# A change to a kernel

A Trainium2 kernel in Tile. Each change is traced through the code before it is run; then its result is given, and at the end why.

## The inputs

From the reference program:

~~~python
D_MODEL = 2048
BATCH = 1
SEQ = 512
DEPTH = 2
DEC_BATCH = 8
DEC_SEQ = 4
PAST_LEN = 2048
PAGE_SIZE = 128
N_ATTN_LAYERS = (DEPTH + 1) // 2
N_SSM_LAYERS = DEPTH // 2
N_HEADS = 16
N_KV_HEADS = 4
HEAD_DIM = 128
ATTN_WIDTH = N_HEADS * HEAD_DIM
KV_GROUP = N_HEADS // N_KV_HEADS
N_IDX_HEADS = 16
IDX_DIM = 64
TOPK_MAX = 256
Q_BLOCK = 128
ATTN_SPLITS = (ATTN_WIDTH, N_KV_HEADS * HEAD_DIM, N_KV_HEADS * HEAD_DIM, ATTN_WIDTH,
               N_IDX_HEADS * IDX_DIM, IDX_DIM, N_IDX_HEADS)
ATTN_IN_COLS = sum(ATTN_SPLITS)
NUM_BUCKETS = 32
MAX_EXACT = NUM_BUCKETS // 2
MAX_DISTANCE = 128
SSM_WIDTH = D_MODEL
SSM_GROUP = 16
SSM_GROUPS = SSM_WIDTH // SSM_GROUP
SSM_STATE = 64
SSM_BLOCK = 128
DT_MIN = 0.001
DT_MAX = 0.1
PLE_DIM = 256
RMS_EPS = 1e-6
kernel_name = "dsa_s5_hybrid_decode_step"
F32 = jnp.float32
~~~

The reference program's inputs, by name, type and shape:

~~~text
x_prompt: float32 [1, 512, 2048]
x_sample: float32 [8, 4, 2048]
cache_k: float32 [1, 160, 128, 4, 128]
cache_v: float32 [1, 160, 128, 4, 128]
cache_kidx: float32 [1, 160, 128, 64]
state_ssm_re: float32 [1, 8, 128, 64]
state_ssm_im: float32 [1, 8, 128, 64]
page_table: int32 [8, 16]
p_prompt: float32 [2, 1, 512, 256]
p_sample: float32 [2, 8, 4, 256]
norm_w: float32 [2, 2048]
final_norm_w: float32 [2048]
rel_bias: float32 [32, 16]
attn_w_in: float32 [1, 2048, 6224]
attn_w_out: float32 [1, 2048, 2048]
ssm_w_in: float32 [1, 2048, 4096]
ssm_lambda_re: float32 [1, 128, 64]
ssm_lambda_im: float32 [1, 128, 64]
ssm_log_dt: float32 [1, 128]
ssm_b_re: float32 [1, 128, 64, 16]
ssm_b_im: float32 [1, 128, 64, 16]
ssm_c_re: float32 [1, 128, 16, 64]
ssm_c_im: float32 [1, 128, 16, 64]
ssm_d: float32 [1, 2048]
ssm_w_glu: float32 [1, 2048, 2048]
ssm_b_glu: float32 [1, 2048]
ssm_w_out: float32 [1, 2048, 2048]
ple_norm_w: float32 [2, 2048]
ple_w_gate: float32 [2, 2048, 2048]
ple_w_proj: float32 [2, 256, 2048]
~~~

## The kernel

This version passes the check below. Parts that the changes do not touch are left out, as marked.

~~~python
import math
from contextlib import ExitStack, nullcontext
import numpy as np
import concourse.bass as bass
import concourse.tile as tile
from concourse import mybir
from concourse.bass import IndirectOffsetOnAxis, ds
from concourse._compat import with_exitstack
F32 = mybir.dt.float32
F32R = mybir.dt.float32r
BF16 = mybir.dt.bfloat16
I32 = mybir.dt.int32
AF = mybir.ActivationFunctionType
ALU = mybir.AluOpType
AX = mybir.AxisListType
PSUM = bass.MemoryType.PSUM
P = 128
D = 2048
KB = 16
SEQ = 512
NB = 8
TS = 4
T = 544
HT = 272
PAST = 2048
NPOOL = 160
NPG = 16
TOPK_P = 128
TOPK_S = 256
EPS = 1e-6
BIG = 1e30
INADM = -3.0e38
MARK = -3.4e38
QSC = 128 ** -0.5
LS = PAST + 32
def _lay_cols(a):
    k, n = a.shape
    return np.ascontiguousarray(a.reshape(k // P, P, n // P, P).transpose(2, 1, 0, 3))
def _perm1():
    order = []
    for kr in range(8):
        k = 7 - kr
        if k < 4:
            order += [SEQ + 4 * b + k for b in range(NB)]
        order += [8 * c + k for c in range(64)]
    return np.array(order)
# ... lines 47 to 86 left out
def lay_inputs(i):
# ... lines 88 to 92 left out
    out["x"] = x.T.reshape(KB, P, T)
    pp = np.stack([cat(f("p_prompt")[l], f("p_sample")[l], 256) for l in range(2)])
    pp[1] = pp[1][perm]
    out["p"] = pp.transpose(0, 2, 1).reshape(2, 2, P, T)
    out["ck"] = f("cache_k")[0].transpose(0, 3, 2, 1).reshape(NPOOL * P, 512)
    out["cv"] = f("cache_v")[0].reshape(NPOOL * P, 512)
    out["cki"] = f("cache_kidx")[0].transpose(0, 2, 1).reshape(NPOOL * 64, P)
    out["pt"] = f("page_table").reshape(1, NB * NPG)
    cols = lambda a: a.reshape(-1, KB, P).transpose(2, 1, 0)
    out["nw"] = np.concatenate([cols(f("norm_w")), cols(f("ple_norm_w")), cols(f("final_norm_w")),
                                cols(f("ssm_b_glu"))], axis=2)
    out["rb"] = f("rel_bias")
    w = f("attn_w_in")[0]
    out["wq"] = _lay_cols(w[:, :2048])
    out["wk"] = _lay_cols(w[:, 2048:2560])
    out["wv"] = _lay_cols(w[:, 2560:3072])
    out["wg"] = _lay_cols(w[:, 3072:5120])
    out["wqi"] = _lay_cols(w[:, 5120:6144])
    out["wki"] = w[:, 6144:6224].reshape(KB, P, 80).transpose(1, 0, 2)
    out["wo"] = _lay_cols(f("attn_w_out")[0])
    ws = f("ssm_w_in")[0]
    wu = ws[:, :2048].reshape(D, KB, 8, 16).transpose(0, 1, 3, 2).reshape(D, 2048)
    out["wu"] = _lay_cols(wu)
    out["wg1"] = _lay_cols(ws[:, 2048:])
    out["wglu"] = _lay_cols(f("ssm_w_glu")[0])
    out["wo1"] = _lay_cols(f("ssm_w_out")[0])
    out["wpg"] = np.stack([_lay_cols(f("ple_w_gate")[l]) for l in range(2)])
    out["wpp"] = f("ple_w_proj").reshape(2, 2, P, 4, 512).transpose(0, 3, 2, 1, 4)
    gpn = lambda a: a.reshape(64, 2, 64).transpose(1, 2, 0).reshape(P, 64)
    dupn = lambda a: np.concatenate([a.T, a.T], axis=0)
    both = lambda a: np.concatenate([gpn(a), dupn(a)], axis=1)
    ldt = np.broadcast_to(f("ssm_log_dt")[0][:, None], (P, 64))
    out["lam"] = np.stack([both(f("ssm_lambda_re")[0]), both(f("ssm_lambda_im")[0]), both(ldt)], axis=1)
    b_re, b_im = f("ssm_b_re")[0], f("ssm_b_im")[0]
    b1 = lambda a: a.reshape(64, 2, 64, 16).transpose(1, 2, 0, 3).reshape(P, 64, 16)
    out["b1"] = np.stack([b1(b_re), b1(b_im)], axis=1)
    bn = lambda a: a.transpose(1, 0, 2)
    out["b2"] = np.stack([np.concatenate([bn(b_re), bn(b_im)]), np.concatenate([bn(b_im), bn(b_re)])], axis=1)
    c_re, c_im = f("ssm_c_re")[0], f("ssm_c_im")[0]
    cn = lambda a: a.transpose(2, 0, 1)
    out["c2"] = np.stack([np.concatenate([cn(c_re), cn(c_im)]), np.concatenate([cn(c_im), cn(c_re)])], axis=1)
    dd = f("ssm_d")[0].reshape(32, 4, 16)
    d2 = np.zeros((4, 32, 32), np.float32)
    d2[:, :16, :] = dd.transpose(1, 2, 0)
    out["sd"] = d2.reshape(P, 32)
    h0 = lambda a: a[0].reshape(NB, 64, 2, 64).transpose(2, 3, 1, 0).reshape(P, 64, NB)
    out["h0"] = np.stack([h0(f("state_ssm_re")), h0(f("state_ssm_im"))], axis=1)
    out["c_a"], out["c_b"] = _consts()
    return {k: np.ascontiguousarray(v) for k, v in out.items()}
OUT_SHAPES = [(KB, P, T), (4, P, T), (4, P, T), (64, T), (2, P, 64), (2, P, 64, NB)]
def unlay_outputs(o):
    y, k, v, ki, sp, ss = o
    inv = np.empty(T, np.int64)
    inv[_perm1()] = np.arange(T)
    y = np.ascontiguousarray(y.reshape(D, T).T[inv])
    kv = lambda a: np.ascontiguousarray(a.transpose(2, 0, 1))
    k, v, ki = kv(k), kv(v), np.ascontiguousarray(ki.T)
    g = lambda a: np.ascontiguousarray(a.reshape(2, 64, 64).transpose(2, 0, 1).reshape(1, 1, P, 64))
    gs = lambda a: np.ascontiguousarray(a.reshape(2, 64, 64, NB).transpose(3, 2, 0, 1).reshape(1, NB, P, 64))
    return (y[:SEQ].reshape(1, SEQ, D), y[SEQ:].reshape(NB, TS, D),
            k[:SEQ].reshape(1, 1, SEQ, 4, P), v[:SEQ].reshape(1, 1, SEQ, 4, P), ki[:SEQ].reshape(1, 1, SEQ, 64),
            g(sp[0]), g(sp[1]),
            k[SEQ:].reshape(1, NB, TS, 4, P), v[SEQ:].reshape(1, NB, TS, 4, P), ki[SEQ:].reshape(1, NB, TS, 64),
            gs(ss[0]), gs(ss[1]))
@with_exitstack
def trunk(ctx: ExitStack, tc: tile.TileContext, a: dict, outs: list, upto: int = 99, dbg: dict = None):
    nc = tc.nc
    pe, act, dve, pool, sp = nc.tensor, nc.scalar, nc.vector, nc.gpsimd, nc.sync
    o_y, o_k, o_v, o_ki, o_sp, o_ss = outs
    dbg = dbg or {}
    def opn(st, name, bufs=1, side="left"):
        return st.enter_context(tc.tile_pool(name=name, bufs=bufs, side=side, reuse_waits="tile"))
    const = opn(ctx, "const")
    wp = opn(ctx, "wp", 3)
    xpool, tpool = [None], [None]
    plin = ctx.enter_context(tc.tile_pool(name="plin", bufs=2, space=PSUM))
    pps = ctx.enter_context(tc.tile_pool(name="pps", bufs=4, space=PSUM))
    def bank(name):
        return pps.tile([P, 512], F32, name=name, tag="ps")
    def lin2(name):
        return plin.tile([P, 2, 512], F32, name=name, tag="lin")
    def mm(out, lhsT, rhs, start, stop):
        pe.matmul(out, lhsT=lhsT, rhs=rhs, start=start, stop=stop)
    ca = const.tile([P, CA_N], F32, name="ca")
    sp.dma_start(ca, a["c_a"])
    ident = ca[:, CA_ID:CA_ID + P]
    nw = const.tile([P, KB, 6], F32, name="nw")
    sp.dma_start(nw, a["nw"])
    rstd = const.tile([P, T], F32, name="rstd")
    def halves(t):
        return t.rearrange("p (c n) -> p c n", c=2)
    rstd2 = halves(rstd)
    def new_x(pl=None):
        return ((pl or xpool[0]).tile([P, T], F32R, name="xh", tag="xh"),
                (pl or xpool[0]).tile([P, T], F32R, name="xl", tag="xl"))
    def split(x, src, wcol=None):
        xh, xl = x
        if wcol is None:
            act.activation(xh, src, AF.Copy)
            dve.tensor_tensor(xl, src, xh.bitcast(F32), op=ALU.subtract)
        else:
            act.activation(xh, src, AF.Copy, scale=wcol)
            dve.scalar_tensor_tensor(xl, src, wcol, xh.bitcast(F32), op0=ALU.mult, op1=ALU.subtract)
        return x
    def make_x(src, wcol=None, pl=None):
        return split(new_x(pl), src, wcol)
    lo_eng = [dve]
    def load_w(src, shape):
        n = shape[0] * shape[1]
        raw = wp.tile([P, 1024], F32, name="wraw", tag="wraw", bufs=2)
        hi = wp.tile([P, 1024], F32R, name="whi", tag="whi")
        lo = wp.tile([P, 1024], F32R, name="wlo", tag="wlo")
        sp.dma_start(raw[:, :n].rearrange("p (k m) -> p k m", k=shape[0]), src)
        act.activation(hi[:, :n], raw[:, :n], AF.Copy)
        lo_eng[0].tensor_tensor(lo[:, :n], raw[:, :n], hi[:, :n].bitcast(F32), op=ALU.subtract)
        return (hi[:, :n].rearrange("p (k m) -> p k m", k=shape[0]),
                lo[:, :n].rearrange("p (k m) -> p k m", k=shape[0]))
    def mm3(outs2, wh, wl, x, first, last):
        xh, xl = x
        for n, (w_, x_) in enumerate(((wh, xh), (wh, xl), (wl, xh))):
            for c in range(2):
                mm(outs2[c], w_, x_[:, c * HT:(c + 1) * HT], first and n == 0, last and n == 2)
    def linear(wsrc, X, nblk, evac, M=P, first=None):
        for m in range(nblk):
            ps = lin2("lin")
            for hf in range(2):
                wh, wl = first[hf] if first and m == 0 else load_w(wsrc(m, hf), (8, M))
                for k in range(8):
                    kk = hf * 8 + k
                    mm3([ps[:M, c, :HT] for c in range(2)], wh[:, k, :], wl[:, k, :], X[kk], kk == 0, kk == 15)
            evac(m, ps[:M, :, :HT])
            yield
    def wblk(w):
        return lambda m, hf: w[m][:, hf * 8:(hf + 1) * 8, :]
    def weave(main, side, n, drain=True):
        for i, _ in enumerate(main):
            for _ in range(n(i) if callable(n) else n):
                next(side, None)
        if drain:
            for _ in side:
                pass
    def run(gen):
        for _ in gen:
            pass
    def chain(*gens):
        for g in gens:
            yield from g
    def tmp(name):
        return tpool[0].tile([P, T], F32, name=name, tag="t")
    class Norm:
        def __init__(self, *accs):
            self.accs = accs
            self.seen = set()
        def add(self, src, which=0):
            acc, eng = self.accs[which], (dve, pool)[which]
            if which not in self.seen:
                self.seen.add(which)
                act.activation(acc, src, AF.Square)
            else:
                sq = tmp("sq")
                act.activation(sq, src, AF.Square)
                eng.tensor_tensor(acc, acc, sq, op=ALU.add)
        def rstd(self, out):
            var = self.accs[0]
            t = tmp("nr")
            for c in range(2):
                cc = slice(c * HT, (c + 1) * HT)
                ps = bank("nps")
                for i, acc in enumerate(self.accs):
                    mm(ps[:, :HT], ca[:, CA_ONE:CA_ONE + P], acc[:, cc], i == 0, i == len(self.accs) - 1)
                dve.tensor_scalar(var[:, cc], ps[:, :HT], EPS, None, op0=ALU.add)
                act.activation(out[:, cc], var[:, cc], AF.Sqrt)
                dve.reciprocal(out[:, cc], out[:, cc])
                dve.tensor_tensor(t[:, cc], out[:, cc], out[:, cc], op=ALU.mult)
                dve.tensor_tensor(t[:, cc], t[:, cc], var[:, cc], op=ALU.mult)
                dve.tensor_scalar(t[:, cc], t[:, cc], -0.5, 1.5, op0=ALU.mult, op1=ALU.add)
                dve.tensor_tensor(out[:, cc], out[:, cc], t[:, cc], op=ALU.mult)
            return out
    l0 = ctx.enter_context(ExitStack())
    up = opn(l0, "up", 17)
    def unit(name):
        return up.tile([P, T], F32, name=name, tag="u")
    dsg = tc.dram_tile([KB, P, T], F32, name="dsg")
    dh1 = tc.dram_tile([KB, P, T], F32, name="dh1")
    attn = l0.enter_context(ExitStack())
    ac = opn(attn, "ac")
    xs = ctx.enter_context(ExitStack())
    xpool[0] = opn(xs, "xp", 16, "right")
    st0 = attn.enter_context(ExitStack())
    tpool[0] = opn(st0, "tu", 3)
    ac2 = opn(st0, "ac2")
    nst = st0.enter_context(ExitStack())
    n0p = opn(nst, "n0p")
    wki = lambda m, hf: a["wki"][:, hf * 8:(hf + 1) * 8, :]
    first = [load_w(wki(0, hf), (8, 80)) for hf in range(2)]
    n0 = Norm(*[n0p.tile([P, T], F32, name=f"nacc{i}") for i in range(2)])
    X = []
    for k in range(KB):
        xu = unit("xin")
        (sp if k % 2 else act).dma_start(xu, a["x"][k])
        X.append(make_x(xu, nw[:, k, 0:1]))
        n0.add(xu, int(k % 3 == 2))
    n0.rstd(rstd)
    nst.close()
    negid = ac.tile([P, P], BF16, name="negid")
    dve.tensor_scalar(negid, ident, BIG, None, op0=ALU.mult)
    nsel = [ac.tile([P, 128 * (tt + 1)], BF16, name=f"nsel{tt}") for tt in range(4)]
    expd = ac.tile([P, 4, P], BF16, name="expd")
    nsel_s = ac.tile([P, LS], BF16, name="nsel_s")
    pti = ac.tile([P, NB * NPG], I32, name="pti")
    sp.dma_start(pti, bass.AP(tensor=a["pt"].tensor, offset=a["pt"].offset, ap=[[0, P], [1, NB * NPG]]))
    idk = ac.tile([P, NB * NPG], I32, name="idk")
    dve.tensor_scalar(idk, pti, 128.0, ca[:, CA_ROW:CA_ROW + 1], op0=ALU.mult, op1=ALU.add)
    idi = ac.tile([P, 4, NPG], I32, name="idi")
    for b2 in range(2):
        rows = slice(64 * b2, 64 * b2 + 64)
        dve.tensor_scalar(idi[rows], pti[rows].rearrange("p (r e j) -> p r e j", e=2, j=NPG)[:, :, b2], 64.0,
                          ca[rows, CA_ROW + 1:CA_ROW + 2], op0=ALU.mult, op1=ALU.add)
    dvec = tc.dram_tile([16, P, 384], F32, name="dvec")
    HS = P * 384
    kw = tmp("kw")
    kz = [ac2.tile([P, T], F32, name=f"kz{i}") for i in range(2)]
    cb = ac2.tile([P, CB_OH], F32, name="cb")
    sp.dma_start(cb, a["c_b"][:, :CB_OH])
    def tables():
        cbb = tmp("cbb")
        sp.dma_start(cbb[:, :512], a["c_b"][:, CB_EX:])
        dve.tensor_copy(expd, cbb[:, :512].rearrange("p (a b) -> p a b", a=4))
        cbb = tmp("cbb")
        sp.dma_start(cbb[:, :512], a["c_b"][:, CB_OH:CB_EX])
        dve.tensor_copy(nsel[0], cbb[:, 384:512])
        rb = ac2.tile([32, 16], F32, name="rb")
        sp.dma_start(rb, a["rb"])
        vps = bank("vps")
        mm(vps[:16, :384], rb, cbb[:32, :384], True, True)
        vec = tmp("vec")
        act.copy(vec[:16, :384], vps[:16, :384])
        sp.dma_start(dvec, vec[:16, None, :384].to_broadcast([16, P, 384]))
    pool.memset(kz[0][64:128], 0.0)
    pool.memset(kz[1][0:64], 0.0)
    def evac_ki(m, ps):
        dve.tensor_tensor(halves(kw[:80]), ps, rstd2[:80], op=ALU.mult)
        act.copy(kz[0][0:64], kw[0:64])
        sp.dma_start(kz[1][64:128], kw[0:64])
        sp.dma_start(o_ki, kw[0:64])
    run(linear(wki, X, 1, evac_ki, M=80, first=first))
    tables()
    qi = [unit(f"qi{m}") for m in range(8)]
    def evac_qi(m, ps):
        dve.tensor_tensor(halves(qi[m]), ps, rstd2, op=ALU.mult)
    prm = st0.enter_context(ExitStack())
    pq = opn(prm, "pq")
    ops = []
    W = 192
    cnt = [0]
    def pt_(name=None):
        cnt[0] += 1
        return pq.tile([P, W], F32, name=f"pq{cnt[0]}" if name is None else name)
    def tt(o, x, y, op):
        ops.append(lambda: dve.tensor_tensor(o, x, y, op=op))
        return o
    def tsc(o, x, s1, s2, op0, op1=None):
        if op1 is None:
            ops.append(lambda: dve.tensor_scalar(o, x, s1, None, op0=op0))
        else:
            ops.append(lambda: dve.tensor_scalar(o, x, s1, s2, op0=op0, op1=op1))
        return o
    MAGIC = 12582912.0
    M_, A_, S_ = ALU.mult, ALU.add, ALU.subtract
    ni = pq.tile([P, W], I32, name="ni")
    def horner(o, x, cs):
        tsc(o, x, cs[0], cs[1], M_, A_)
        for c in cs[2:]:
            tt(o, o, x, M_)
            tsc(o, o, c, None, A_)
        return o
    tn, tr, tq = pt_(), pt_(), pt_()
    def expf(o, x):
        tsc(o, x, -87.0, 88.0, ALU.max, ALU.min)
        tsc(tn, o, 1.0 / math.log(2.0), MAGIC, M_, A_)
        tsc(tn, tn, MAGIC, None, S_)
        tsc(tr, tn, -0.693359375, None, M_)
        tt(tr, tr, o, A_)
        tsc(tq, tn, 2.12194440e-4, None, M_)
        tt(tr, tr, tq, A_)
        horner(o, tr, [1.0 / math.factorial(n) for n in range(8, -1, -1)])
        tsc(tn, tn, 127.0, 8388608.0, A_, M_)
        ops.append(lambda: dve.tensor_copy(ni, tn))
        return tt(o, o, ni.bitcast(F32), M_)
    lam = pq.tile([P, 3, W], F32, name="lam")
# ... lines 383 to 402 left out
    for _ in range(2):
# ... lines 404 to 407 left out
    one = pq.tile([P, 2, W], F32, name="one")
    dve.memset(one[:, 0], 1.0)
    dve.memset(one[:, 1], 0.0)
    a1 = pq.tile([P, 2, W], F32, name="a1")
# ... lines 412 to 414 left out
    co = pq.tile([P, 2, W], F32, name="co")
# ... lines 416 to 433 left out
    def powers():
# ... lines 435 to 437 left out
        for n in range(2, 9):
            w = pq.tile([P, 2, W], F32, name="pw", bufs=3)
            dve.tensor_tensor(w[:, 0], p[:, 0], ar, op=M_)
            dve.tensor_tensor(tq, p[:, 1], ai, op=M_)
            dve.tensor_tensor(w[:, 0], w[:, 0], tq, op=S_)
            yield
            dve.tensor_tensor(w[:, 1], p[:, 0], ai, op=M_)
            dve.tensor_tensor(tq, p[:, 1], ar, op=M_)
            dve.tensor_tensor(w[:, 1], w[:, 1], tq, op=A_)
            sp.dma_start(dpw[:, :, n], w)
            if n in (4, 8):
                e3 = pq.tile([P, 3, 64], F32, name="e3")
# ... lines 450 to 452 left out
                sp.dma_start(dpa[n // 4 - 1], e3)
            yield
            p = w
    def param_ops():
        for op in ops:
            op()
            yield
        yield from powers()
    params = param_ops()
    weave(linear(wblk(a["wqi"]), X, 8, evac_qi), params, 24)
    prm.close()
    ks = st0
    vtok = ac.tile([P, 4, 512], F32, name="vtok")
    vnew = ac.tile([32, 512], F32, name="vnew")
    kT = [ac.tile([P, T], F32, name=f"kT{g}") for g in range(4)]
    qpad = ac.tile([P, NB, 4, 32], F32, name="qpad")
# ... lines 469 to 471 left out
    def prompt_scores():
        wtok, sc = [], []
        for tt in range(1, 4):
            wps = bank("wps")
            pe.transpose(wps[:, :80], kw[:80, tt * P:(tt + 1) * P], ident[:80, :80])
            w_ = ip.tile([P, 16], F32, name=f"wtok{tt}")
            act.activation(w_, wps[:, 64:80], AF.Copy, scale=1.0 / 32)
            wtok.append(w_)
        def scores(tt):
            S = P * (tt + 1)
            s = ip2.tile([P, 512], F32, name="sc")[:, :S]
            sc.append(s)
            for h in range(16):
                qps = bank("qps")
                mm(qps[:, :S], qi[h // 2][:, tt * P:(tt + 1) * P], kz[h % 2][:, :S], True, True)
                rl = ip2.tile([P, 512], F32, name="rl")
                act.activation(rl[:, :S], qps[:, :S], AF.Relu)
                wcol = wtok[tt - 1][:, h:h + 1]
                if h == 0:
                    dve.tensor_scalar(s[:, :S - P], rl[:, :S - P], wcol, None, op0=ALU.mult)
                    dve.scalar_tensor_tensor(s[:, S - P:], rl[:, S - P:S], wcol, cb[:, CB_M0:CB_M0 + P],
                                             op0=ALU.mult, op1=ALU.add)
                else:
                    dve.scalar_tensor_tensor(s, rl[:, :S], wcol, s, op0=ALU.mult, op1=ALU.add)
                if h % 2:
                    yield
        def select(tt):
            s = sc[tt - 1]
            for r in range(TOPK_P // 8):
                m8 = ip2.tile([P, 8], F32, name="m8")
                dve.max(m8, s)
                dve.match_replace(s, m8, s, MARK)
                if r % 2:
                    yield
            dve.tensor_scalar(nsel[tt], s, MARK, None, op0=ALU.is_gt)
        yield from chain(scores(1), scores(2), select(1), scores(3))
        yield "rest"
        yield from chain(select(2), select(3))
    def sample_scores():
        qbd = ip.tile([P, 4, P], F32, name="qbd")
        pool.memset(qbd, 0.0)
        qis = ip2.tile([P, 512], F32, name="rl")[:, :256].rearrange("p (m c) -> p m c", m=8)
        for m in range(8):
            pool.tensor_copy(qis[:, m, :], qi[m][:, SEQ:T])
        for h2 in range(2):
            sps = bank("sps")
            mm(sps[:, :256], cb[:, CB_S0 + h2 * P:CB_S0 + (h2 + 1) * P], qis.rearrange("p m c -> p (m c)"), True, True)
            sv = sps[:, :256].rearrange("p (m r e t) -> p r e m t", m=8, r=4, e=2)
            for b2 in range(2):
                rows = slice(64 * b2, 64 * b2 + 64)
                for pr in range(4):
                    act.copy(qbd[rows, pr, 64 * b2:64 * b2 + 64].rearrange("p (m e t) -> p e m t", m=8, e=2)[:, h2],
                             sv[rows, pr, b2])
        yield
        wps = bank("wps")
        mm(wps[:, :32], cb[:80, CB_REP:CB_REP + P], kw[:80, SEQ:T], True, True)
        wbd = ip.tile([P, 4, 32], F32, name="wbd")
        pool.memset(wbd, 0.0)
        dve.scalar_tensor_tensor(wbd[:, :, :8], wps[:, :32].rearrange("p (a b) -> p a b", a=4), 1.0 / 32,
                                 cb[:, None, CB_WM:CB_WM + 8].to_broadcast([P, 4, 8]), op0=ALU.mult, op1=ALU.mult)
        kn = ip.tile([P, 32], F32, name="kn")
        pool.tensor_tensor(kn, kz[0][:, SEQ:T], kz[1][:, SEQ:T], op=ALU.add)
        ssc = ip.tile([P, LS], F32, name="ssc")
        yield
        for c in range(5):
            n = 512 if c < 4 else 32
            acc = bank("sacc")
            for pr in range(4):
                if c < 4:
                    kt = ip2.tile([P, 512], F32, name="kit", bufs=2)
                    for j in range(4):
                        pool.indirect_dma_start(kt[:, j * P:(j + 1) * P], None, a["cki"],
                                                IndirectOffsetOnAxis(ap=idi[:, pr, 4 * c + j:4 * c + j + 1], axis=0))
                else:
                    kt = kn
                qps = bank("sqps")
                mm(qps[:, :n], qbd[:, pr, :], kt[:, :n], True, True)
                rl = ip2.tile([P, 512], F32, name="rl")
                act.activation(rl[:, :n], qps[:, :n], AF.Relu)
                mm(acc[32 * pr:32 * pr + 32, :n], wbd[:, pr, :], rl[:, :n], True, True)
                yield
            if c < 4:
                act.copy(ssc[:, c * 512:(c + 1) * 512], acc)
            else:
                dve.tensor_tensor(ssc[:, PAST:LS], acc[:, :32], cb[:, CB_SM:CB_SM + 32], op=ALU.add)
        for r in range(TOPK_S // 8):
            m8 = ip2.tile([P, 8], F32, name="m8")
            dve.max(m8, ssc)
            dve.match_replace(ssc, m8, ssc, MARK)
            yield
        dve.tensor_scalar(nsel_s, ssc, MARK, None, op0=ALU.is_gt)
    def evac_k(m, ps):
        dve.tensor_tensor(halves(kT[m]), ps, rstd2, op=ALU.mult)
        sp.dma_start(o_k[m], kT[m])
    def evac_v(m, ps):
        v = tmp("v")
        dve.tensor_tensor(halves(v), ps, rstd2, op=ALU.mult)
        sp.dma_start(o_v[m], v)
        tp = bank("vtp")
        for tt in range(4):
            pe.transpose(tp[:, tt * P:(tt + 1) * P], v[:, tt * P:(tt + 1) * P], ident)
        act.copy(vtok[:, :, m * P:(m + 1) * P], tp.rearrange("p (a b) -> p a b", a=4))
        tp = bank("vtp")
        pe.transpose(tp[:32, :P], v[:, SEQ:T], ident)
        act.copy(vnew[:, m * P:(m + 1) * P], tp[:32, :P])
    q = []
    def evac_q(h, ps):
        q.append(unit(f"q{h}"))
        dve.scalar_tensor_tensor(halves(q[h]), ps, -QSC, rstd2, op0=ALU.mult, op1=ALU.mult)
        g, r = h // 4, h % 4
        src = q[h][:, SEQ:T].rearrange("p (b e t) -> p e b t", e=2, t=4)
        dst = qpad.rearrange("p (b e) g (f t r) -> p e f g r b t", e=2, f=2, t=4)
        for e in range(2):
            pool.tensor_copy(dst[:, e, e, g, r], src[:, e])
    def idx():
        ps_, ss_ = prompt_scores(), sample_scores()
        for v in ps_:
            yield
            if v == "rest":
                break
        for _ in range(22):
            next(ss_)
            next(ps_, None)
            yield
        yield from ps_
        yield from ss_
    weave(chain(linear(wblk(a["wk"]), X, 4, evac_k), linear(wblk(a["wv"]), X, 4, evac_v),
                linear(wblk(a["wq"]), X, 16, evac_q)),
          idx(), 5)
    st0.close()
    st1 = attn.enter_context(ExitStack())
    sgo = opn(st1, "sgo")
    sgs = sgo.tile([P, KB, 32], F32, name="sgs")
    osamp = sgo.tile([P, KB, 32], F32, name="osamp")
    bS = sgo.tile([P, 256], F32, name="bS")
    bN = sgo.tile([P, 32], F32, name="bN")
# ... lines 608 to 625 left out
    def evac_gate(m, ps):
        g = tmp("g")
        dve.scalar_tensor_tensor(halves(g), ps, 0.5, rstd2, op0=ALU.mult, op1=ALU.mult)
        th = tmp("th")
        act.activation(th, g, AF.Tanh)
        dve.scalar_tensor_tensor(g, th, 1.0, g, op0=ALU.add, op1=ALU.mult)
        sp.dma_start(dsg[m], g)
        pool.tensor_copy(sgs[:, m, :], g[:, SEQ:T])
    paged = []
    def load_page(src, b, j, dst):
        col = b * NPG + j
        if j % 2 == 0:
            pool.indirect_dma_start(dst, None, src, IndirectOffsetOnAxis(ap=idk[:, col:col + 1], axis=0))
            return
        cm = tc.issue_after(paged[-8].ins) if len(paged) >= 8 else nullcontext()
        with cm:
            pg = sp.value_load(pti[0:1, col:col + 1], min_val=0, max_val=NPOOL - 1)
        paged.append(sp.dma_start(dst, src.rearrange("(n p) e -> n p e", p=P)[ds(pg, 1)].rearrange("o p e -> (o p) e")))
    def load_chunk(src, pr, c, name):
        tiles = []
        for b2 in range(2):
            t = kv(name)
            for j in range(2):
                load_page(src, 2 * pr + b2, 2 * c + j, t[:, j, :])
            tiles.append(t)
        return tiles
    def kv(name):
        return ap_.tile([P, 2, 512], F32, name=name, tag="kv", bufs=4)
    def pair(pr):
        L = ap_.tile([P, LS], F32, name="L", bufs=1)
        mx = ap_.tile([P, 8], F32, name="mx")
        nxt = load_chunk(a["ck"], pr, 0, "kt")
        for c in range(9):
            n = 256 if c < 8 else 32
            lp = bank("slp")
            cur = nxt
            if c < 7:
                nxt = load_chunk(a["ck"], pr, c + 1, "kt")
            for b2 in range(2):
                b = 2 * pr + b2
                kt = cur[b2]
                for g in range(4):
                    rhs = kt[:, :, g * P:(g + 1) * P] if c < 8 else kT[g][:, SEQ:T]
                    out = lp[32 * g:32 * g + 32, :n]
                    if c < 8:
                        out = out.rearrange("p (j s) -> p j s", j=2)
                    mm(out, qpad[:, b, g, :], rhs, b2 == 0, False)
            mm(lp[:, :n], expd[:, pr, :], nsel_s[:, c * 256:c * 256 + n], False, True)
            if c < 7:
                act.copy(L[:, c * 256:c * 256 + n], lp[:, :n])
            else:
                dve.tensor_tensor(L[:, c * 256:c * 256 + n], lp[:, :n], bS if c == 7 else bN, op=ALU.add)
            yield
        dve.tensor_reduce(mx[:, 0:1], L, axis=AX.X, op=ALU.min)
        act.activation(L, L, AF.Exp, bias=mx[:, 0:1], scale=-1.0, accum_out=mx[:, 2:3])
# ... lines 681 to 683 left out
        for c in range(9):
            tp = bank("stp")
            pt_ = ap_.tile([P, 2, P], F32, name="pt")
            if c < 8:
# ... lines 688 to 693 left out
                for b2 in range(2):
                    vt = cur[b2]
                    for j in range(2):
                        for g in range(4):
                            mm(av[b2][32 * g:32 * g + 32, :P], pt_[:, j, 32 * g:32 * g + 32],
                               vt[:, j, g * P:(g + 1) * P], c == 0 and j == 0, False)
            else:
                pe.transpose(tp[:32, :P], L[:, PAST:LS], ident)
                act.copy(pt_[:32, 0, :], tp[:32, :P])
                for b2 in range(2):
                    for g in range(4):
                        mm(av[b2][32 * g:32 * g + 32, :P], pt_[:32, 0, 32 * g:32 * g + 32],
                           vnew[:, g * P:(g + 1) * P], False, True)
            yield
        for b2 in range(2):
            ot = ap_.tile([P, 2, P], F32, name="pt")[:, 0]
# ... lines 710 to 713 left out
            act.copy(osamp.rearrange("p (g r) (b t) -> p b g r t", g=4, b=8)[:, 2 * pr + b2], src[:, b2])
        yield
    pairs = chain(*[pair(pr) for pr in range(4)])
    weave(linear(wblk(a["wg"]), X, 16, evac_gate), pairs, 4, drain=False)
    xs.close()
    st2 = ctx.enter_context(ExitStack())
    hp = opn(st2, "hp", 2, "right")
    bias = [hp.tile([P, 512], F32, name=f"bias{i}", bufs=1) for i in range(3)]
    for b in bias:
        pool.memset(b[:, :256], 0.0)
    def head(h):
# ... lines 725 to 728 left out
        sg = hp.tile([P, SEQ], F32, name="sg")
        sp.dma_start(sg, dsg[h][:, :SEQ])
        pT = hp.tile([P, 4, 512], F32, name="pT")
        st = hp.tile([P, 3, 4], F32, name="st")
        for tt in range(4):
            S = P * (tt + 1)
            if tt % 2 == 0:
                lp2 = lin2("lp")
            lp = lp2[:, tt % 2, :]
            mm(lp[:, :S], q[h][:, tt * P:(tt + 1) * P], kT[g][:, :S], True, False)
            mm(lp[:, :S], negid, nsel[tt], False, True)
            pr_ = hp.tile([P, 512], F32, name="pr", bufs=8)
            dve.tensor_tensor_reduce(pr_[:, :S], lp[:, :S], bh[:, 512 - S:], 1.0, 3.0e38, ALU.add, ALU.min,
# ... lines 742 to 750 left out
            if tt == 1:
                yield
        yield
        op = bank("op")
        for s in range(4):
# ... lines 756 to 772 left out
    XO = [make_x(q[h]) for h in range(16)]
# ... lines 774 to 778 left out
    pwr = pc.tile([P, 9, W], F32, name="pwr2")
    pwi = pc.tile([P, 9, W], F32, name="pwi2")
    co = pc.tile([P, 2, W], F32, name="co2")
# ... lines 782 to 788 left out
    sd = pc.tile([P, 32], F32, name="sd")
# ... lines 790 to 793 left out
    z16 = pc.tile([16, 112], F32, name="z16")
# ... lines 795 to 800 left out
    def ssm_matrices():
        kall = None
        for m in range(16):
            g4 = slice(4 * m, 4 * m + 4)
            b1 = pw.tile([P, 2, 4, 16], F32, name="b1")
            sp.dma_start(b1, a["b1"][:, :, g4])
            bb = pw.tile([P, 2, 4, 16], F32, name="bb")
            tb = pw.tile([P, 4, 16], F32, name="tb")
# ... lines 809 to 815 left out
            mt = pw.tile([P, 2, 4, P], F32, name="mt", bufs=1)
            tm = pw.tile([P, 4, P], F32, name="tm_", bufs=1)
# ... lines 818 to 829 left out
            mo = pw.tile([P, 2, 4, P], F32, name="mo", bufs=1)
# ... lines 831 to 838 left out
            b2 = pw.tile([P, 2, 8, 16], F32, name="b2")
            sp.dma_start(b2, a["b2"][:, :, g8])
            c2 = pw.tile([P, 2, 8, 16], F32, name="c2")
            sp.dma_start(c2, a["c2"][:, :, g8])
            b8 = pw.tile([P, 9, 16], F32, name="b8")
            t8 = pw.tile([P, 8, 16], F32, name="t8")
# ... lines 845 to 849 left out
            cat_ = pw.tile([P, 8, 9, 16], F32, name="cat", bufs=1)
            tct = pw.tile([P, 9, 16], F32, name="tct")
# ... lines 852 to 857 left out
            if m % 8 == 0:
                kall = pc.tile([P, 16, P], F32, name="kall")
            kp = bank("kp")
            for g in range(8):
                i, qq = g % 4, g // 4
                mm(kp[32 * i:32 * i + 32, qq * P:(qq + 1) * P],
                   b8.rearrange("p g j -> p (g j)")[:, 16 * g:16 * g + 32],
                   cat_[:, g, 0:8, :].rearrange("p k j -> p (k j)"), True, True)
            q0 = 2 * (m % 8)
            act.copy(kall[:, q0:q0 + 2, :], kp[:, :256].rearrange("p (q c) -> p q c", q=2))
# ... lines 868 to 870 left out
            if m % 8 == 7:
                for i in range(4):
                    for kr in range(8):
                        n = (kr + 1) * 16
                        off = (64 * (m // 8) + i) * P * P + kr * 2048 + (7 - kr) * 16
                        sp.dma_start(bass.AP(tensor=dT.tensor, offset=dT.offset + off,
                                             ap=[[P, 16], [4 * P * P, 16], [1, n]]),
                                     kall[32 * i:32 * i + 16, :, :n])
            yield
    n1 = Norm(tmp("nacc"))
    h1 = []
    def evac_o(m, ps):
        xu = unit("xr")
        sp.dma_start(xu, a["x"][m])
        dve.tensor_tensor(halves(xu), ps, halves(xu), op=ALU.add)
        n1.add(xu)
        h1.append(xu)
    matrices = ssm_matrices()
    weave(linear(wblk(a["wo"]), XO, 16, evac_o), matrices, 1, drain=False)
    if "h1" in dbg:
        for m in range(16):
            sp.dma_start(dbg["h1"][m], h1[m])
    if upto <= 1:
        return
    def ple(l, hin, ncol, emit, side=iter(())):
        nm = emit["norm"]
        Xh = [make_x(hin[k], nw[:, k, ncol:ncol + 1]) for k in range(KB)]
        pxs = ctx.enter_context(ExitStack())
        pxp = opn(pxs, "pxp", 2)
        px = []
        for k in range(2):
            pu = tmp("pu")
            sp.dma_start(pu, a["p"][l, k])
            px.append(make_x(pu, pl=pxp))
        r2 = halves(nm.rstd(tmp("rstd")))
        proj = [None]
        def evac(m, ps):
            if m % 4 == 0:
                proj[0] = load_w(a["wpp"][l, m // 4], (2, 512))
            wh, wl = proj[0]
            cs = slice((m % 4) * P, (m % 4 + 1) * P)
            pps_ = [bank("pp") for _ in range(2)]
            for k in range(2):
                mm3([t[:, :HT] for t in pps_], wh[:, k, cs], wl[:, k, cs], px[k], k == 0, k == 1)
            g = tmp("pg")
            dve.scalar_tensor_tensor(halves(g), ps, 0.5, r2, op0=ALU.mult, op1=ALU.mult)
            act.activation(g, g, AF.Tanh)
            for c in range(2):
                cc = slice(c * HT, (c + 1) * HT)
                dve.scalar_tensor_tensor(g[:, cc], g[:, cc], 1.0, pps_[c][:, :HT], op0=ALU.add, op1=ALU.mult)
            emit["out"](m, g, hin[m])
        weave(linear(wblk(a["wpg"][l]), Xh, 16, evac), side, 1)
        pxs.close()
    n2 = Norm(tmp("nacc"))
    h2 = []
    def out0(m, g, h):
        hn = unit("h2")
        hv = hn[:, 0:256].rearrange("p (k c) -> p k c", k=4)
        gv = g[:, :SEQ].rearrange("p (c k) -> p k c", k=8)
        iv = h[:, :SEQ].rearrange("p (c k) -> p k c", k=8)
        dve.scalar_tensor_tensor(hv, gv[:, 7:3:-1], 0.5, iv[:, 7:3:-1], op0=ALU.mult, op1=ALU.add)
        hv = hn[:, 256:544].rearrange("p (k c) -> p k c", k=4)
        dve.scalar_tensor_tensor(hv[:, :, 8:], gv[:, 3::-1], 0.5, iv[:, 3::-1], op0=ALU.mult, op1=ALU.add)
        gv = g[:, SEQ:].rearrange("p (b k) -> p k b", k=4)
        iv = h[:, SEQ:].rearrange("p (b k) -> p k b", k=4)
        dve.scalar_tensor_tensor(hv[:, :, :8], gv[:, 3::-1], 0.5, iv[:, 3::-1], op0=ALU.mult, op1=ALU.add)
        n2.add(hn)
        h2.append(hn)
        sp.dma_start(dh1[m], hn)
    ple(0, h1, 2, {"norm": n1, "out": out0}, matrices)
    pre.close()
    if "h2" in dbg:
        for m in range(16):
            sp.dma_start(dbg["h2"][m], h2[m])
    if upto <= 2:
        return
    X = [make_x(h2[k], nw[:, k, 1:2]) for k in range(KB)]
    ss = ctx.enter_context(ExitStack())
    n2.rstd(rstd)
    f0.close()
    l0.close()
    sc_ = opn(ss, "sc")
    tpool[0] = opn(ss, "tu3", 4)
    sw = opn(ss, "sw", 2)
    Hh = [sc_.tile([P, 2, 32, 73], F32, name=f"Hb{i}") for i in range(2)]
    h0c = sc_.tile([P, 2, 64, NB], F32, name="h0c")
    Sh = [sc_.tile([P, 2, 32, NB], F32, name=f"Ss{i}") for i in range(2)]
    sp.dma_start(h0c, a["h0"])
    for i in range(2):
        pool.tensor_copy(Hh[i][:, :, :, 0:8], h0c[:, :, 32 * i:32 * i + 32])
        pool.memset(Hh[i][:, :, :, 8:9], 0.0)
    A4, A8 = sc_.tile([P, 3, 64], F32, name="A4"), sc_.tile([P, 3, 64], F32, name="A8")
    sp.dma_start(A4, dpa[0])
    sp.dma_start(A8, dpa[1])
    dus = tc.dram_tile([KB, P, 8, 80], F32, name="dus")
    zt = sc_.tile([P, KB, 8], F32, name="zt")
    pool.memset(zt, 0.0)
    for kr in range(8):
        off = kr * 10240 + (72 if kr >= 4 else 0)
        sp.dma_start(bass.AP(tensor=dus.tensor, offset=dus.offset + off, ap=[[80, P], [P * 640, KB], [1, 8]]), zt)
    def evac_u(m, ps):
        u = tmp("u")
        dve.tensor_tensor(halves(u), ps, rstd2, op=ALU.mult)
        base = dus.offset + m * P * 640
        dst = lambda off, kr0, n: bass.AP(tensor=dus.tensor, offset=base + kr0 * 10240 + off,
                                          ap=[[80, P], [10240, 4], [1, n]])
        lo = u[:, 0:256].rearrange("p (k c) -> p k c", k=4)
        hi = u[:, 256:544].rearrange("p (k c) -> p k c", k=4)
        sp.dma_start(dst(8, 0, 64), lo)
        sp.dma_start(dst(0, 4, 72), hi)
        sp.dma_start(dst(72, 0, 8), hi[:, :, :8])
        uR = sw.tile([P, 8, 80], F32, name="uR")
        sp.dma_start(uR, dus[m])
        mi = sw.tile([P, 2, 4, P], F32, name="mi")
        sp.dma_start(mi, dmi[m])
        for ri in range(2):
            sb = bank("sb")
            for gp in range(4):
                for e in range(2):
                    mm(sb[64 * e:64 * e + 64, gp * 72:(gp + 1) * 72], mi[:, ri, gp, 64 * e:64 * e + 64],
                       uR[:, 2 * gp + e, 8:80], True, True)
            sv = sb[:, :288].rearrange("p (g c) -> p g c", g=4)
            mg = slice(4 * (m % 8), 4 * (m % 8) + 4)
            act.copy(Hh[m // 8][:, ri, mg, 9:73], sv[:, :, :64])
            act.copy(Sh[m // 8][:, ri, mg, :], sv[:, :, 64:72])
    dhs = tc.dram_tile([P, P, 72], F32, name="dhs")
    def scan(i):
        Hb, Ss = Hh[i], Sh[i]
        gs = slice(32 * i, 32 * i + 32)
        for c in range(9, 72):
            t1 = sw.tile([P, 2, 32], F32, name="t1")
            t2 = sw.tile([P, 2, 32], F32, name="t2")
            dve.tensor_tensor(t1, A8[:, 0:1, gs].to_broadcast([P, 2, 32]), Hb[:, :, :, c], op=ALU.mult)
            dve.tensor_tensor(t2, A8[:, 1:3, gs], Hb[:, ::-1, :, c], op=ALU.mult)
            dve.tensor_tensor(t1, t1, t2, op=ALU.add)
            dve.tensor_tensor(Hb[:, :, :, c + 1], Hb[:, :, :, c + 1], t1, op=ALU.add)
            yield
        for ri in range(2):
            for e in range(2):
                sp.dma_start(bass.AP(tensor=dhs.tensor, offset=dhs.offset + (64 * i + e) * P * 72 + ri * 64 * 72,
                                     ap=[[72, 64], [2 * P * 72, 32], [1, 72]]),
                             Hb[64 * e:64 * e + 64, ri, :, 0:72])
        fin = sc_.tile([P, 2, 32], F32, name=f"fin{i}")
        dve.tensor_copy(fin, Hb[:, :, :, 72])
        sp.dma_start(o_sp.rearrange("r p g -> p r g")[:, :, gs], fin)
        for ri in range(2):
            t1 = tmp("st1")[:, :256].rearrange("p (g b) -> p g b", b=NB)
            dve.tensor_tensor(t1, A4[:, 0, gs, None].to_broadcast([P, 32, NB]), h0c[:, ri, gs], op=ALU.mult)
            dve.tensor_tensor(Ss[:, ri], Ss[:, ri], t1, op=ALU.add)
            dve.tensor_tensor(t1, A4[:, 1 + ri, gs, None].to_broadcast([P, 32, NB]), h0c[:, 1 - ri, gs], op=ALU.mult)
            dve.tensor_tensor(Ss[:, ri], Ss[:, ri], t1, op=ALU.add)
        sp.dma_start(o_ss.rearrange("r p g b -> p r g b")[:, :, gs].rearrange("p r g b -> p r (g b)"),
                     Ss.rearrange("p r g b -> p r (g b)"))
        yield
    scan0, scan1 = scan(0), scan(1)
    weave(linear(wblk(a["wu"]), X, 16, evac_u), scan0, lambda i: 8 if i >= 7 else 0, drain=False)
    dy = tc.dram_tile([KB, P, T], F32, name="dy")
    def outputs(m):
        uR = sw.tile([P, 8, 80], F32, name="uR")
        sp.dma_start(uR, dus[m])
        hR = sw.tile([P, 8, 72], F32, name="hR")
        sp.dma_start(hR, dhs[8 * m:8 * m + 8].rearrange("g p c -> p g c"))
        tm = sw.tile([P, 8, P], F32, name="tm")
        sp.dma_start(tm, dT[8 * m:8 * m + 8].rearrange("g p c -> p g c"))
        cm = sw.tile([P, 8, P], F32, name="cm")
        sp.dma_start(cm, dca[m])
        yt = sw.tile([72, 8, P], F32, name="yt")
        for hf in range(2):
            yb = bank("yb")
            for gi in range(4):
                g = 4 * hf + gi
                mm(yb[:72, gi * P:(gi + 1) * P], uR[:, g, 0:72], tm[:, g, :], True, False)
                mm(yb[:72, gi * P:(gi + 1) * P], hR[:, g, :], cm[:, g, :], False, True)
            act.copy(yt.rearrange("p k (g j) -> p g k j", g=8)[:, 4 * hf:4 * hf + 4],
                     yb[:72, :].rearrange("p (g k j) -> p g k j", g=4, k=8))
        yu = tmp("yu")
        for part in range(2):
            tb = bank("ytp")
            for i in range(4):
                k = 7 - (4 * part + i)
                pe.transpose(tb[:, i * 72:(i + 1) * 72], yt[:, k, :], ident[:72, :72])
            tv = tb[:, :288].rearrange("p (k c) -> p k c", k=4)
            if part == 0:
                act.copy(yu[:, 0:256].rearrange("p (k c) -> p k c", k=4), tv[:, :, 8:])
            else:
                act.copy(yu[:, 256:544].rearrange("p (k c) -> p k c", k=4), tv)
        t = tmp("yg")
        act.activation(t, yu, AF.Square)
        dve.tensor_scalar(t, t, 0.044715, 1.0, op0=ALU.mult, op1=ALU.add)
        dve.tensor_tensor(t, t, yu, op=ALU.mult)
        act.activation(t, t, AF.Tanh, scale=math.sqrt(2.0 / math.pi))
        dve.scalar_tensor_tensor(yu, t, 1.0, yu, op0=ALU.add, op1=ALU.mult)
        sp.dma_start(dy[m], yu)
    def evac_g1(m, ps):
        g = tmp("g")
        dve.scalar_tensor_tensor(halves(g), ps, 0.5, rstd2, op0=ALU.mult, op1=ALU.mult)
        th = tmp("th")
        act.activation(th, g, AF.Tanh)
        dve.scalar_tensor_tensor(g, th, 1.0, g, op0=ALU.add, op1=ALU.mult)
        sp.dma_start(dsg[m], g)
    for i, _ in enumerate(linear(wblk(a["wg1"]), X, 16, evac_g1)):
        for _ in range(8):
            next(scan0, None) if i == 0 else next(scan1, None)
        if i == 0:
            run(scan0)
            for _ in range(8):
                next(scan1, None)
        if i >= 9:
            run(scan1)
        outputs(i)
    ss.close()
    l1 = ctx.enter_context(ExitStack())
    up = opn(l1, "up1", 17)
    tpool[0] = opn(l1, "tu4", 8)
    XY = []
    for k in range(KB):
        yu = tmp("yl")
        sp.dma_start(yu, dy[k])
        XY.append(make_x(yu))
    bh = const.tile([P, KB], F32, name="bh")
    dve.tensor_scalar(bh, nw[:, :, 5], 0.5, None, op0=ALU.mult)
    z = []
    def evac_glu(m, ps):
        sg = tmp("sgl")
        sp.dma_start(sg, dsg[m])
        yu = tmp("yl")
        sp.dma_start(yu, dy[m])
        u = unit("z")
        act.activation(halves(u), ps, AF.Tanh, bias=bh[:, m:m + 1], scale=0.25)
        dve.scalar_tensor_tensor(u, u, 1.0, yu, op0=ALU.add, op1=ALU.mult)
        dve.scalar_tensor_tensor(u, u, 0.25, sg, op0=ALU.mult, op1=ALU.mult)
        z.append(u)
    run(linear(wblk(a["wglu"]), XY, 16, evac_glu))
    XZ = [make_x(z[k]) for k in range(KB)]
    n3 = Norm(tmp("nacc"))
    h3 = []
    def evac_o1(m, ps):
        hu = unit("h3")
        sp.dma_start(hu, dh1[m])
        dve.tensor_tensor(halves(hu), ps, halves(hu), op=ALU.add)
        n3.add(hu)
        h3.append(hu)
    run(linear(wblk(a["wo1"]), XZ, 16, evac_o1))
    n4 = Norm(tmp("nacc"))
    h4 = []
    def out1(m, g, h):
        dve.scalar_tensor_tensor(h, g, 0.5, h, op0=ALU.mult, op1=ALU.add)
        n4.add(h)
        h4.append(h)
    ple(1, h3, 3, {"norm": n3, "out": out1})
    rf = n4.rstd(tmp("rstd"))
    for m in range(16):
        dve.scalar_tensor_tensor(h4[m], h4[m], nw[:, m, 4:5], rf, op0=ALU.mult, op1=ALU.mult)
        sp.dma_start(o_y[m], h4[m])
def kernel(**inputs):
    import concourse.bacc as _bacc
    from concourse.bass_utils import run_bass_kernel_spmd as _run
    nc = _bacc.Bacc("TRN2", target_bir_lowering=False, num_devices=1)
    arrays, args = {}, {}
    for name, v in lay_inputs(inputs).items():
        arrays[f"in_{name}_dram"] = v
        args[name] = nc.dram_tensor(f"in_{name}_dram", v.shape, mybir.dt.from_np(v.dtype), kind="ExternalInput").ap()
    outs = [nc.dram_tensor(f"out_{i}_dram", s, F32, kind="ExternalOutput").ap() for i, s in enumerate(OUT_SHAPES)]
    with tile.TileContext(nc) as tc:
        trunk(tc, args, outs)
    r = _run(nc, [arrays], core_ids=[0])
    return unlay_outputs([np.asarray(r.results[0][f"out_{i}_dram"]) for i in range(len(OUT_SHAPES))])
~~~

## The check

Each version is built for the chip and then run in the instruction-level simulator with its race detector on. The run must end, and the outputs must be finite and agree with the reference within bounds. A version can fail by a data race, a semaphore race, a deadlock, NaN or inf, wrong values, a read of memory that it has not written, or a refusal by the build. The simulator fills memory that was never written with NaN and refuses most reads of bytes that still belong to an earlier tile. Tile gives a tile its slot at its first write; tiles of one tag take their slots in the order in which the code first writes them, while other ready work may be reordered; a deadlock over slots is found when the kernel is built.

## Change 1, to the kernel above

~~~diff
--- before.py
+++ after.py
@@ -220,14 +220,19 @@
                 for k in range(8):
                     kk = hf * 8 + k
                     mm3([ps[:M, c, :HT] for c in range(2)], wh[:, k, :], wl[:, k, :], X[kk], kk == 0, kk == 15)
-            evac(m, ps[:M, :, :HT])
-            yield
+                    if kk == 15:
+                        evac(m, ps[:M, :, :HT])
+                    if kk % 4 == 3:
+                        yield
     def wblk(w):
         return lambda m, hf: w[m][:, hf * 8:(hf + 1) * 8, :]
-    def weave(main, side, n, drain=True):
+    def weave(main, side, rate, drain=True):
+        due = 0.0
         for i, _ in enumerate(main):
-            for _ in range(n(i) if callable(n) else n):
+            due += rate(i // 4) / 4 if callable(rate) else rate / 4
+            while due >= 1.0:
                 next(side, None)
+                due -= 1.0
         if drain:
             for _ in side:
                 pass
@@ -1069,6 +1074,9 @@
         dve.scalar_tensor_tensor(g, th, 1.0, g, op0=ALU.add, op1=ALU.mult)
         sp.dma_start(dsg[m], g)
     for i, _ in enumerate(linear(wblk(a["wg1"]), X, 16, evac_g1)):
+        if i % 4 != 3:
+            continue
+        i //= 4
         for _ in range(8):
             next(scan0, None) if i == 0 else next(scan1, None)
         if i == 0:
~~~

### Trace

1. The diff, hunk by hunk.
 - `linear`: `evac` moves inside the k loop under `kk == 15`, and the generator yields at kk = 3, 7, 11, 15, so four times per block. Touches the PSUM tag "lin" (2 tiles of 2 banks), the `whi`/`wlo` tags (3 slots each) and the `X` tiles.
 - `weave`: an accumulator `due` grows by a quarter of the rate on every yield. A callable rate gets `i // 4`. Touches every side generator: `params`, `idx()`, `pairs`, `matrices`, `scan0`.
 - The `wg1` loop: skips trips with `i % 4 != 3`, then divides `i` by 4. Touches `scan0`, `scan1` and `outputs(i)`.

2. `linear` by itself. Do the accumulation flags or the evacuation order change? In trip kk = 0 the first `mm3` starts both banks, in kk = 15 it stops them, and only then does `evac(m, ps[:M, :, :HT])` run. That is the order of the old code. kk = 15 occurs once per block (hf = 1, k = 7), so evac runs once. The yield with kk = 15 comes after the evac. The yields with kk = 3, 7 and 11 come while `ps` is still accumulating and before the block's evac.

3. Can side matmuls disturb an open group? The Trainium skill's PSUM page states that a first matmul clears bits only in its own bank and the quadrants it writes. The visible side generators call `bank(...)`, which is the separate pool `pps`; `lin2` appears in `linear` and in `head`, and `head` runs after the `wg` linear. The open "lin" banks are not touched. Closed.

4. Float arithmetic in `due`. Rates 24, 5, 4, 1 and 8 give 6, 1.25, 1, 0.25 and 2, all exact in binary. Over one block the four increments add up to the old count for a constant multiple: 24, 4, 1, 8. Rate 5 gives 1, 1, 1, 2 in a block. Totals match the old ones.

5. The `params` weave (`wqi`, 8 blocks, 192 steps, then drain). Its tiles live in `pq` and the qi evacuations in `up`; no shared tile is printed. Parts of `powers` are left out. No new producer-consumer pair is seen.

6. The `idx()` weave. The tag "u" has 17 slots; 8 qi tiles are live, so q0 to q8 fit and q9 needs a freed qi slot. Does q9's write still follow the last qi read? q9 is evacuated in block 4 + 4 + 9 = 17. Before that evac, 17 * 4 + 3 = 71 yields have passed, giving floor(88.75) = 88 side steps. `scores(1)`, `scores(2)`, `select(1)`, `scores(3)` are 8 yields each, 32 in all, the "rest" step is the 33rd, and the qis copies come in the 34th. All qi readers are emitted well before q9, and more steps precede it than the old 85. For "ps", `sacc` holds one of four banks across yields, and `vtp` banks are copied out inside one evac, leaving three banks to rotate.

7. The `pairs` weave: one step per yield, 64 in total as before, with `drain=False`, so the rest begins at the same place. `evac_gate` uses `tmp`, `sgs` and `dsg`; the printed part of `pair` reads none of these. Part of `pair` is left out.

8. The two `matrices` weaves: 0.25 per yield reaches 1.0 at yields 3, 7, 11 and so on, always after an evac. The order is identical to the old one. In `ple`, the `proj` weights hold one of three `whi` slots over four blocks and two remain for the halves, unchanged.

9. The `wg1` loop: yields 3, 7, ... 63 give i = 0 to 15, each after `evac_g1(i)`. `dsg`, `scan0`, `scan1` and `outputs(i)` keep their places.

10. The `wu` weave: `weave(linear(wblk(a["wu"]), X, 16, evac_u), scan0, lambda i: 8 if i >= 7 else 0, drain=False)`. The old weave asked for the first eight steps at i = 7, after evac_u(7). Where does the new one start? Yields 0 to 27 have `i // 4` at most 6, so nothing runs. Yield 28 is kk = 3 of block 7: `i // 4` = 7, the rate is 8 / 4 = 2, `due` = 2.0, and two scan steps run. Yields 29 and 30 run two more each. Only then come kk = 15 and `evac_u(7)`.

11. What do those six steps read? `evac_u(7)` has `mg = slice(28, 32)` and writes `Hh[0][:, ri, 28:32, 9:73]` through `act.copy(Hh[m // 8][:, ri, mg, 9:73], sv[:, :, :64])`. Before it, groups 28 to 31 of `Hh[0]` hold only columns 0 to 7 (h0 copy) and column 8 (memset). The first scan step, c = 9, runs `dve.tensor_tensor(t1, A8[:, 0:1, gs].to_broadcast([P, 2, 32]), Hb[:, :, :, c], op=ALU.mult)` over all 32 groups, so it reads column 9 of groups 28 to 31, for which no write exists earlier in the program. The last op of that step also reads column 10 there.

12. Could the scheduler put evac_u(7) first? Tile takes dependencies in traced order: the scan's read is traced first, so the later `act.copy` is a write after a read and waits for it. No edge makes the read wait for the copy. The fault holds on every schedule.

13. What do the bytes hold? `Hb0` is a tile of pool `sc`, opened after `f0.close()` and `l0.close()`, with a slot given by its earlier h0 copy. The region is space released by the layer-0 pools, or else never-written fill. Either way the bytes read are not this tile's data. Were the read let through, columns 10 to 15 of groups 28 to 31 would get garbage, then be overwritten by the late copy without the carried `A8` term, so values would be wrong as well.

14. Weighing. The slot, bank and count questions came out unchanged. The one certain fault is the scan of `Hh[0]` starting three quarter-blocks too early, and the first thing met is the read of column 9 in groups 28 to 31 before any write. The NaN or wrong values would only come after it. The forecast is a refused read of unwritten or stale memory.

Verdict before the run: it reads memory that it has not written, or goes out of bounds (chance of passing: 3 in 100).

### Result

The version read memory that it had not written, or went out of bounds.

~~~text
RuntimeError: Attempt to read data for sbuf tensor Hb0_16666 (id: 1537) accessed memory that's potentially conflicting with
  - h2_15325 (line 279, id: 1415)
  - h2_15461 (line 279, id: 1424)
  - h2_16011 (line 279, 
~~~

## Trying a fix

Steps 10 and 11 found this fault. The refused tensor `Hb0_16666` (id 1537) is `Hh[0]`, read before `evac_u(7)` fills groups 28 to 31. The `h2` tiles 15325 (id 1415) and 15461 (id 1424) still own those bytes; the list is cut after 16011.

~~~diff
--- before.py
+++ after.py
@@ -1029,5 +1029,5 @@
         yield
     scan0, scan1 = scan(0), scan(1)
-    weave(linear(wblk(a["wu"]), X, 16, evac_u), scan0, lambda i: 8 if i >= 7 else 0, drain=False)
+    weave(linear(wblk(a["wu"]), X, 16, evac_u), scan0, lambda i: 8 if i >= 8 else 0, drain=False)
     dy = tc.dram_tile([KB, P, T], F32, name="dy")
     def outputs(m):
~~~

The first scan step now comes at yield 32, after `evac_u(7)` at yield 31 has written the last groups of `Hh[0]`. Yields 32 to 63 give 64 steps: 63 columns and the closing part, just enough, and `run(scan0)` covers any remainder before `outputs(0)`. No tile or slot is added. The changed interleaving could still expose a slot deadlock or a later fault that the refused read hid; neither is seen in the printed lines. Chance of passing: 94 in 100.

The patched version passed the check.

The run confirms that starting at yield 32 lets the `wu` weave and everything after it pass; the patched version was not run on a chip. It cures the fault, since `evac_u(7)` is now traced before the first scan step. It gives up the two steps of yield 31, which already follow that evacuation; handing `weave`'s callable the yield index would keep them. All other quarter-block steps of the change stay.

## Why change 1 failed

The rule is the check's own: the simulator refuses most reads of a tile's bytes before that tile writes them; here they still belonged to earlier tiles. Before the change `linear` yielded once per block, after its `evac`, so a gate on block 7 opened only when the last groups of `Hh[0]` had been written.

A chip would be harmed (not run): the late copy would overwrite columns 10 to 15 of those groups, dropping the carried `A8` term.

The trace in hindsight. Steps 10 and 11 decided it, and they hold: two steps on each of yields 28, 29 and 30 make six, c = 9 to 14, which write columns 10 to 15, as step 13 has it.

Step 13 left open whether the bytes were released layer-0 space or never-written fill; the message settles it as `h2` tiles. The column of the refused read is not shown.

Steps 5 and 7 rested partly on left-out lines of `powers` and `pair`; the patched version keeps those weaves, and it passed. No second fault showed.

To carry over. When a generator gains yields inside a block, map every block-index gate on a side generator to the exact yield, and check that the block's evacuation comes before the first side step that reads its output.
